# A change to a kernel

A Trainium2 kernel in Tile for eight cores. Each change is traced through the code before it is run; then its result is given, and at the end why.

## The inputs

From the reference program:

~~~python
D_MODEL = 1024
BATCH = 1
SEQ = 256
DEPTH = 2
N_A = DEPTH // 2
N_B = DEPTH - N_A
GLA_HEADS = 4
GLA_KD = D_MODEL // 2
GLA_VD = D_MODEL
GLA_DK = GLA_KD // GLA_HEADS
GLA_DV = GLA_VD // GLA_HEADS
GLA_RANK = 16
GLA_TAU = 16.0
GLA_CHUNK = 64
FOX_HEADS = 16
FOX_HEAD_DIM = 64
FOX_WIDTH = FOX_HEADS * FOX_HEAD_DIM
FOX_BLOCK = 128
D_FF = 2816
PLE_DIM = 256
LN_EPS = 1e-5
DEEPNORM_ALPHA = (2 * DEPTH) ** 0.25
DEEPNORM_BETA = (8 * DEPTH) ** -0.25
kernel_name = "yoco_gla_fox_macaron_deepnorm"
_drawn_inputs = setup_float32
def setup_float32(seed: int = 0) -> dict:
    key = jax.random.key(0)
    ks = jax.random.split(key, 32)
    f32 = jnp.float32
    def nrm(k, shape, fan_in, scale=1.0):
        return jax.random.normal(k, shape, f32) * (scale * fan_in ** -0.5)
    def gain(k, shape):
        return 1.0 + 0.02 * jax.random.normal(k, shape, f32)
    def bias(k, shape):
        return 0.02 * jax.random.normal(k, shape, f32)
    gla_in_width = 2 * GLA_KD + 2 * GLA_VD + GLA_RANK
    return {
        "x": jax.random.normal(ks[0], (BATCH, SEQ, D_MODEL), f32),
        "p": jax.random.normal(ks[1], (DEPTH, BATCH, SEQ, PLE_DIM), f32),
        "ffn1_w_in": nrm(ks[2], (DEPTH, D_MODEL, 2 * D_FF), D_MODEL),
        "ffn1_w_out": nrm(ks[3], (DEPTH, D_FF, D_MODEL), D_FF, DEEPNORM_BETA),
        "ln1_g": gain(ks[4], (DEPTH, D_MODEL)),
        "ln1_b": bias(ks[5], (DEPTH, D_MODEL)),
        "gla_w_in": nrm(ks[6], (N_A, D_MODEL, gla_in_width), D_MODEL),
        "gla_w_a2": nrm(ks[7], (N_A, GLA_RANK, GLA_KD), GLA_RANK),
        "gla_b_a": bias(ks[8], (N_A, GLA_KD)),
        "gla_gn_g": gain(ks[9], (N_A, GLA_VD)),
        "gla_gn_b": bias(ks[10], (N_A, GLA_VD)),
        "gla_w_o": nrm(ks[11], (N_A, GLA_VD, D_MODEL), GLA_VD, DEEPNORM_BETA),
        "fox_w_kvf": nrm(ks[12], (D_MODEL, 2 * FOX_WIDTH + FOX_HEADS), D_MODEL),
        "fox_b_f": 2.0 + 2.0 * jax.random.uniform(ks[13], (FOX_HEADS,), f32),
        "fox_w_in": nrm(ks[14], (N_B, D_MODEL, 2 * FOX_WIDTH), D_MODEL),
        "fox_w_o": nrm(ks[15], (N_B, FOX_WIDTH, D_MODEL), FOX_WIDTH, DEEPNORM_BETA),
        "ln2_g": gain(ks[16], (DEPTH, D_MODEL)),
        "ln2_b": bias(ks[17], (DEPTH, D_MODEL)),
        "ffn2_w_in": nrm(ks[18], (DEPTH, D_MODEL, 2 * D_FF), D_MODEL),
        "ffn2_w_out": nrm(ks[19], (DEPTH, D_FF, D_MODEL), D_FF, DEEPNORM_BETA),
        "ple_w_gate": nrm(ks[20], (DEPTH, D_MODEL, D_MODEL), D_MODEL),
        "ple_w_proj": nrm(ks[21], (DEPTH, PLE_DIM, D_MODEL), PLE_DIM, DEEPNORM_BETA),
        "ln3_g": gain(ks[22], (DEPTH, D_MODEL)),
        "ln3_b": bias(ks[23], (DEPTH, D_MODEL)),
    }
def setup_float32(seed=0):
    import zlib
    import numpy as np
    out = dict(_drawn_inputs(seed))
    spreads = {}
    factors = {'gla_w_a2': 2.913,
     'gla_b_a': 8.0,
     'gla_gn_g': 26.735,
     'gla_gn_b': 27.406,
     'fox_b_f': 30.576}
    for name, (base, spread) in spreads.items():
        noise = np.random.default_rng([zlib.crc32(name.encode()), seed]).standard_normal(out[name].shape)
        drawn = base * np.exp(spread * noise) if base else spread * noise
        out[name] = __import__('jax').numpy.asarray(drawn.astype(out[name].dtype))
    for name, factor in factors.items():
        out[name] = (out[name] * factor).astype(out[name].dtype)
    return out
def setup_inputs():
    return {k: jnp.asarray(v).astype(jnp.bfloat16) for k, v in setup_float32(0).items()}
~~~

## The kernel

This version passes the check below.

~~~python
import heapq
from concourse import mybir
import concourse.bass as bass
from concourse.masks import make_identity, make_lower_triangular, make_upper_triangular
G = [list(range(8))]
AF = mybir.ActivationFunctionType
OP = mybir.AluOpType
BF = mybir.dt.bfloat16
F32 = mybir.dt.float32
I32 = mybir.dt.int32
CORES = ("core_a", "core_b", "hbm")
ALPHA = 4.0 ** 0.25
EPS = 1e-5
NEG = -1.0e9
OFF = 5.5
SETL, SETS = "natural_log_exp_and_others", "silu_and_others"
def input_shard_spec():
    return {
        "ffn1_w_out": (None, CORES, None),
        "ffn2_w_out": (None, CORES, None),
        "gla_w_o": (None, CORES, None),
        "fox_w_o": (None, CORES, None),
        "gla_gn_g": (None, CORES),
        "gla_gn_b": (None, CORES),
        "ple_w_gate": (None, None, CORES),
        "ple_w_proj": (None, None, CORES),
    }
class Kernel:
    def __init__(self, tc, ins, outs):
        self.tc, self.nc, self.ins, self.out = tc, tc.nc, ins, outs[0]
    def load(self, eng, out, in_):
        ins = eng.dma_start(out=out, in_=in_)
        lst = self.loads
        if eng is self.nc.sync and self.window and len(lst) >= self.window:
            self.tc.add_manual_dep(
                ins.ins, lst[-self.window].ins.name,
                mybir.DependencyInfo(mybir.DependencyClass.Sync, mybir.DependencyReason.DATA),
                reason="load window")
        if eng is self.nc.sync:
            lst.append(ins)
        return ins
    def load_ffn(self, name, l, w, wo):
        nc, ins = self.nc, self.ins
        src = ins[name + "_w_in"][l].rearrange("(p k) n -> p k n", p=128)
        for k in range(0, 8, 2):
            self.load(nc.sync, w[:, k:k + 2, 0, 0:352], src[:, k:k + 2, bass.ds(self.pS * 352, 352)])
            self.load(nc.sync, w[:, k:k + 2, 1, 0:352], src[:, k:k + 2, bass.ds(self.pS * 352 + 2816, 352)])
        so = ins[name + "_w_out"][l]
        for b in range(2):
            self.load(nc.sync, wo[:, b, :], so[b * 128:(b + 1) * 128, :])
        self.load(nc.sync, wo[0:96, 2, :], so[256:352, :])
    def build(self):
        tc, nc, ins = self.tc, self.nc, self.ins
        self.loads, self.window = [], 8
        with tc.sbuf_pool(name="const", bufs=1) as cp, tc.sbuf_pool(name="work", bufs=2) as wp, \
                tc.psum_pool(name="psum", bufs=1) as pp:
            self.cp, self.wp, self.pp = cp, wp, pp
            T = lambda shape, dt, name: cp.tile(shape, dt, name=name)
            self.pS = nc.sync.partition_id()
            x_sb = [self.sb([128, 1024], BF, "part", h) for h in range(2)]
            for h in range(2):
                nc.scalar.dma_start(out=x_sb[h][:], in_=ins["x"][0, h * 128:(h + 1) * 128, :])
            self.ffw, self.ffo = {}, {}
            for key in ("10", "20", "11", "21"):
                self.ffw[key] = T([128, 8, 2, 352], BF, f"ffw{key}")
                self.ffo[key] = T([128, 3, 1024], BF, f"ffo{key}")
            self.load_ffn("ffn1", 0, self.ffw["10"], self.ffo["10"])
            self.lnp = T([128, 3, 2, 2, 8], BF, "lnp")
            for i in range(3):
                for j, s in enumerate("gb"):
                    nc.scalar.dma_start(out=self.lnp[:, i, j, :, :], in_=ins[f"ln{i+1}_{s}"].rearrange("l (p k) -> p l k", p=128))
            gw = ins["gla_w_in"][0].rearrange("(p k) n -> p k n", p=128)
            self.wa = T([128, 8, 16], BF, "wa")
            self.load(nc.sync, self.wa[:], gw[:, :, 3072:3088])
            self.wa2 = T([16, 128], BF, "wa2")
            self.ba = T([1, 128], BF, "ba")
            hS = self.pS // 2
            self.load(nc.sync, self.wa2[0:16, :], ins["gla_w_a2"][0][:, bass.ds(hS * 128, 128)])
            self.load(nc.sync, self.ba[:], ins["gla_b_a"][:, bass.ds(hS * 128, 128)])
            self.gn = T([128, 2], BF, "gn")
            self.load(nc.sync, self.gn[:, 0:1], ins["gla_gn_g"].rearrange("o p -> p o"))
            self.load(nc.sync, self.gn[:, 1:2], ins["gla_gn_b"].rearrange("o p -> p o"))
            self.window = 4
            self.gq = T([128, 8, 128], BF, "gq")
            self.gk = T([128, 8, 128], BF, "gk")
            self.gr = T([128, 8, 128], BF, "gr")
            self.gv = T([128, 8, 256], BF, "gv")
            self.load(nc.sync, self.gr[:], gw[:, :, bass.ds(self.pS * 128 + 2048, 128)])
            self.load(nc.sync, self.gq[:], gw[:, :, bass.ds(hS * 128, 128)])
            self.load(nc.sync, self.gk[:], gw[:, :, bass.ds(hS * 128 + 512, 128)])
            for k in range(0, 8, 4):
                self.load(nc.sync, self.gv[:, k:k + 4], gw[:, k:k + 4, bass.ds(hS * 256 + 1024, 256)])
            self.gwo = T([128, 1024], BF, "gwo")
            self.load(nc.sync, self.gwo[:], ins["gla_w_o"][0])
            self.wgate = T([128, 2, 1024], BF, "wgate")
            self.wproj = T([128, 2, 256], BF, "wproj")
            self.p_sb = T([128, 2, 2, 256], BF, "p_sb")
            self.load(nc.sync, self.p_sb[:].rearrange("t l h n -> t (l h) n"), ins["p"].rearrange("l o (h t) n -> t (l o h) n", t=128))
            self.load(nc.sync, self.wproj[:], ins["ple_w_proj"].rearrange("l (p k) n -> p l (k n)", p=128))
            self.load(nc.sync, self.wgate[:, 0], ins["ple_w_gate"][0].rearrange("(p k) n -> p (k n)", p=128))
            self.load_ffn("ffn2", 0, self.ffw["20"], self.ffo["20"])
            fk = ins["fox_w_kvf"].rearrange("(p k) n -> p k n", p=128)
            fi = ins["fox_w_in"][0].rearrange("(p k) n -> p k n", p=128)
            self.fk = T([128, 8, 128], BF, "fk")
            self.fv = T([128, 8, 130], BF, "fv")
            self.fq = T([128, 8, 128], BF, "fq")
            self.fg = T([128, 8, 128], BF, "fg")
            self.fwo = T([128, 1024], BF, "fwo")
            self.bfr = T([128, 2], BF, "bfr")
            self.load(nc.sync, self.fv[:, :, 128:130], fk[:, :, bass.ds(self.pS * 2 + 2048, 2)])
            self.load(nc.sync, self.fv[:, :, 0:128], fk[:, :, bass.ds(self.pS * 128 + 1024, 128)])
            self.load(nc.sync, self.fk[:], fk[:, :, bass.ds(self.pS * 128, 128)])
            self.load(nc.sync, self.bfr[:], ins["fox_b_f"][bass.ds(self.pS * 2, 2)].unsqueeze(0).to_broadcast([128, 2]))
            self.load_ffn("ffn1", 1, self.ffw["11"], self.ffo["11"])
            self.load(nc.sync, self.fq[:], fi[:, :, bass.ds(self.pS * 128, 128)])
            self.load(nc.sync, self.fg[:], fi[:, :, bass.ds(self.pS * 128 + 1024, 128)])
            self.load(nc.sync, self.fwo[:], ins["fox_w_o"][0])
            self.load(nc.sync, self.wgate[:, 1], ins["ple_w_gate"][1].rearrange("(p k) n -> p (k n)", p=128))
            self.load_ffn("ffn2", 1, self.ffw["21"], self.ffo["21"])
            self.pV = nc.vector.partition_id()
            self.pT = nc.tensor.partition_id()
            warm = T([128, 512], BF, "warm")
            nc.vector.memset(warm[:], 0.0)
            self.ident = T([128, 128], BF, "ident")
            make_identity(nc, self.ident[:])
            self.ident2 = T([128, 3, 128], BF, "ident2")
            identf = T([128, 128], F32, "identf")
            nc.vector.tensor_copy(identf[:], self.ident[:])
            hi = float(1.4140625)
            nc.vector.tensor_scalar(self.ident2[:, 0, :], identf[:], hi, None, op0=OP.mult)
            nc.vector.tensor_scalar(self.ident2[:, 1, :], identf[:], ALPHA - hi, None, op0=OP.mult)
            nc.vector.tensor_scalar(self.ident2[:, 2, :], identf[:], 0.5, None, op0=OP.mult)
            self.own = T([128, 2, 128], BF, "own")
            nc.vector.memset(self.own[:], 0.0)
            nc.vector.tensor_copy(self.own[:, bass.ds(self.pV // 4, 1), :], self.ident2[:, 2:3, :])
            self.sel = T([128, 16], BF, "sel")
            self.selw = T([128, 4, 16], F32, "selw")
            iv = identf[:].rearrange("p (j t) -> p j t", t=16)
            nc.vector.tensor_tensor(self.selw[:], iv[:, 0:4, :], iv[:, 4:8, :], op=OP.add)
            nc.vector.tensor_tensor(self.selw[:, 0:2, :], self.selw[:, 0:2, :], self.selw[:, 2:4, :], op=OP.add)
            nc.vector.tensor_tensor(self.sel[:], self.selw[:, 0, :], self.selw[:, 1, :], op=OP.add)
            self.ones = T([128, 128], BF, "ones")
            nc.vector.memset(self.ones[:], 1.0 / 1024.0)
            self.one = T([1, 128], BF, "one")
            nc.vector.memset(self.one[:], 1.0)
            self.eps = T([128, 1], F32, "eps")
            nc.vector.memset(self.eps[:], EPS)
            self.zeros = T([128, 64], BF, "zeros")
            nc.vector.memset(self.zeros[:], 0.0)
            self.tri = T([128, 256], BF, "tri")
            nc.gpsimd.memset(self.tri[:], 1.0)
            nc.gpsimd.affine_select(out=self.tri[:, 0:128], in_=self.tri[:, 0:128], compare_op=OP.is_ge, fill=0.0,
                                    base=0, pattern=[[1, 128]], channel_multiplier=-1)
            self.neg = T([128, 128], BF, "neg")
            nc.gpsimd.memset(self.neg[:], 0.0)
            nc.gpsimd.affine_select(out=self.neg[:], in_=self.neg[:], compare_op=OP.is_ge, fill=NEG,
                                    base=0, pattern=[[-1, 128]], channel_multiplier=1)
            self.rmask = T([128, 128], F32, "rmask")
            nc.gpsimd.memset(self.rmask[:], 1.0)
            nc.gpsimd.memset(self.rmask[:, 0:1], 0.0)
            nc.gpsimd.memset(self.rmask[:, 64:65], 0.0)
            self.jV = (self.pV % 2) * 128
            self.lnf = T([128, 3, 2, 2, 8], F32, "lnf")
            nc.vector.tensor_scalar(self.lnf[:, :, 0], self.lnp[:, :, 0], 0.375, None, op0=OP.mult)
            nc.vector.tensor_copy(self.lnf[:, :, 1], self.lnp[:, :, 1])
            self.gnf = T([128, 2], F32, "gnf")
            self.bff = T([128, 2], F32, "bff")
            self.a2a = [[T([128, 1024], BF, f"a2a{s}_{h}") for h in range(2)] for s in range(6)]
            self.ag = [[T([128, 8, 128], BF, f"ag{s}_{h}") for h in range(2)] for s in range(6)]
            shared = [t[:] for s in range(6) for h in range(2) for t in (self.a2a[s][h], self.ag[s][h])]
            self.kT = T([128, 256], BF, "kT")
            self.vS = [T([128, 128], BF, f"vS{h}") for h in range(2)]
            self.nl = T([128, 2, 2, 2], BF, "nl")
            self.fl = T([128, 2, 2], F32, "fl")
            self.gstate = T([128, 256], BF, "gstate")
            self.wz = T([128, 8, 128], BF, "wz")
            self.stage = [0, 0]
            E = mybir.EngineType
            with tc.collective(replica_groups=G, shared_outs=shared, sems=24) as cc:
                self.cc = cc
                with tc.manual_schedule(engines={E.PE, E.Activation, E.DVE, E.Pool}):
                    nc.scalar.preload_act_table_set(SETS)
                    wps = self.ps([128, 512], F32, "warmp", "T")
                    for i in range(7):
                        nc.tensor.matmul(wps[:], warm[:, 0:128], warm[:], start=True, stop=True)
                    self.x0 = []
                    self.xown = [None, None]
                    for h in range(2):
                        x0 = T([128, 8, 128], BF, f"x0T{h}")
                        for k4 in range(2):
                            ps = self.ps([128, 4, 128], BF, "xtp", f"{'XZ'[k4]}{h}")
                            for k in range(4):
                                nc.tensor.transpose(ps[:, k, :], x_sb[h][:, k4 * 4 + k::8], self.ident[:])
                            if k4 == 0:
                                nc.vector.tensor_copy(x0[:, 0:4, :], ps[:])
                            else:
                                nc.scalar.copy(x0[:, 4:8, :], ps[:])
                        xo = T([128, 16, 8], BF, f"xown{h}")
                        nc.vector.tensor_copy(xo[:].rearrange("p t k -> p k t"), x0[:, :, bass.ds(self.pV * 16, 16)])
                        self.x0.append(x0)
                        self.xown[h] = xo
                    self.xs = [(lambda k, h=h: self.x0[h][:, k, :]) for h in range(2)]
                    self.merge([self.half(0), self.half(1), self.prep()], [0.0, OFF + 1.9, 6.0])
    def merge(self, gens, starts):
        q = [(s, i) for i, s in enumerate(starts)]
        heapq.heapify(q)
        while q:
            t, i = heapq.heappop(q)
            try:
                dt = next(gens[i])
                heapq.heappush(q, (t + dt, i))
            except StopIteration:
                pass
    def prep(self):
        nc = self.nc
        nc.gpsimd.tensor_copy(self.gnf[:], self.gn[:])
        nc.gpsimd.tensor_copy(self.bff[:], self.bfr[:])
        tp = self.ps([16, 8, 128], BF, "wtp", "T")
        for k in range(8):
            nc.tensor.transpose(tp[:, k, :], self.wa[:, k, :], self.ident[:])
        waT = self.sb([16, 8, 128], BF, "waT", 0)
        nc.vector.tensor_copy(waT[:], tp[:])
        yield 0.8
        for z in range(2):
            wp = self.ps([128, 4, 128], F32, "wzp", "T")
            for k in range(4):
                nc.tensor.matmul(wp[:, k, :], waT[:, z * 4 + k, :], self.wa2[0:16, :], start=True, stop=True)
            nc.scalar.copy(self.wz[:, z * 4:z * 4 + 4, :], wp[:])
            yield 0.8
    def half(self, h):
        yield from self.ffn(h, "10", first=True)
        if h == 1:
            self.nc.scalar.preload_act_table_set(SETL)
        yield from self.reduce_ln(h, 0, 0, 0)
        yield from self.gla(h)
        if h == 1:
            self.nc.scalar.preload_act_table_set(SETS)
        yield from self.reduce_ln(h, 1, 1, 0)
        yield from self.ffn(h, "20", ple=0)
        yield from self.reduce_ln(h, 2, 2, 0)
        yield from self.ffn(h, "11", kvf=True)
        yield from self.reduce_ln(h, 3, 0, 1)
        yield from self.fox(h)
        if h == 1:
            self.nc.scalar.preload_act_table_set(SETS)
        yield from self.reduce_ln(h, 4, 1, 1)
        yield from self.ffn(h, "21", ple=1)
        yield from self.reduce_ln(h, 5, 2, 1)
        yield from self.store(h)
    def ps(self, shape, dt, name, tag):
        return self.pp.tile(shape, dt, name=name, tag=tag, bufs=1)
    def sb(self, shape, dt, name, h):
        return self.wp.tile(shape, dt, name=name, tag=name + f"_{h}", bufs=1)
    def ffn(self, h, key, ple=None, first=False, kvf=False):
        nc = self.nc
        w, wo, xs = self.ffw[key], self.ffo[key], self.xs[h]
        sil, hT = [None] * 3, [None] * 3
        M = (128, 128, 96)
        sil = [self.sb([128, 128], F32, f"sil{b}", h) for b in range(3)]
        hT = [self.sb([128, 128], BF, f"hT{b}", h) for b in range(3)]
        def up(ps, j, b, k, start, stop):
            c = slice(b * 128, b * 128 + M[b])
            nc.tensor.matmul(ps[0:M[b], j, :], w[:, k, 0, c], xs(k), start=start, stop=False)
            nc.tensor.matmul(ps[0:M[b], j + 1, :], w[:, k, 1, c], xs(k), start=False, stop=stop)
        def act(ps, j, b):
            m = M[b]
            nc.scalar.activation(sil[b][0:m], ps[0:m, j, :], AF.Silu)
            nc.vector.scalar_tensor_tensor(hT[b][0:m], sil[b][0:m], 0.5, ps[0:m, j + 1, :], op0=OP.mult, op1=OP.mult)
        if first and h == 0:
            X = self.ps([128, 4, 128], F32, "ffx", f"X{h}")
            Z = self.ps([128, 2, 128], F32, "ffz", f"Z{h}")
            for k in range(8):
                up(Z, 0, 1, k, k == 0, k == 7)
                for b in ((0, 2) if k < 7 else (2, 0)):
                    up(X, b, b, k, k + b == 0, k == 7 and b == 0)
                if k % 2:
                    yield 1.0
            act(Z, 0, 1)
            act(X, 0, 0)
            yield 0.6
            act(X, 2, 2)
            order = (1, 0, 2)
        else:
            for b in range(3):
                ps = self.ps([128, 2, 128], F32, "ffx", f"{'XZX'[b]}{h}")
                for k in range(8):
                    up(ps, 0, b, k, k == 0, k == 7)
                act(ps, 0, b)
                yield 0.9
            order = (0, 1, 2)
        if ple is not None:
            pl = self.ple(h, ple)
            yield 0.3
        if kvf:
            self.kvf_f(h)
        Y = [self.ps([128, 512], F32, f"Y{n}", f"Y{n}") for n in range(2)]
        for i, b in enumerate(order):
            if i == 2 and ple is not None:
                for n in range(2):
                    nc.tensor.matmul(Y[n][:, bass.ds((self.pT % 4) * 128, 128)], self.own[:, n, :], pl[:], start=False, stop=False)
            for n in range(2):
                nc.tensor.matmul(Y[n][:], hT[b][0:M[b]], wo[0:M[b], b, n * 512:(n + 1) * 512], start=(i == 0), stop=(i == 2))
            yield 0.45
        if kvf and h == 1:
            nc.scalar.preload_act_table_set(SETL)
        yield from self.evac_send(h, Y)
        if kvf:
            self.kvf(h)
    def ple(self, h, l):
        nc = self.nc
        xs = self.xs[h]
        pT = self.sb([128, 2, 128], BF, "pT", h)
        tp = self.ps([128, 2, 128], BF, "ptp", "T")
        for kb in range(2):
            nc.tensor.transpose(tp[:, kb, :], self.p_sb[:, l, h, kb::2], self.ident[:])
        nc.vector.tensor_copy(pT[:], tp[:])
        zp = self.ps([128, 2, 128], F32, "zp", "T")
        for k in range(8):
            nc.tensor.matmul(zp[:, 0, :], xs(k), self.wgate[:, l, k * 128:(k + 1) * 128], start=(k == 0), stop=(k == 7))
        for kb in range(2):
            nc.tensor.matmul(zp[:, 1, :], pT[:, kb, :], self.wproj[:, l, kb * 128:(kb + 1) * 128], start=(kb == 0), stop=(kb == 1))
        th = self.sb([128, 128], F32, "plth", h)
        nc.scalar.activation(th[:], zp[:, 0, :], AF.Tanh, scale=0.5)
        pl = self.sb([128, 128], BF, "pl", h)
        nc.vector.scalar_tensor_tensor(pl[:], th[:], 1.0, zp[:, 1, :], op0=OP.add, op1=OP.mult)
        return pl
    def evac_send(self, h, Y):
        nc, cc = self.nc, self.cc
        s = self.stage[h]
        part = self.sb([128, 1024], BF, f"part", h)
        nc.vector.tensor_copy(part[:, 0:512], Y[0][:])
        nc.scalar.copy(part[:, 512:1024], Y[1][:])
        sem = cc.sems[(s * 2 + h) * 2]
        recv = self.a2a[s][h]
        n = cc.remote_dma_broadcast_einops(recv[:], part[:], remote_sem=sem, rearrange="R (S t) f -> S (R t) f")
        cc.wait_inc(sem, n, acquire=[recv[:]])
        yield 0.6
    def reduce_ln(self, h, s, i, l):
        nc, cc = self.nc, self.cc
        recv = self.a2a[s][h]
        S = self.ps([128, 160], F32, "lnS", "S")
        xo = self.xown[h][:].rearrange("p t k -> p (t k)")
        nc.tensor.matmul(S[:, 0:128], self.ident2[:, 0, :], xo, start=True, stop=False)
        nc.tensor.matmul(S[:, 0:128], self.ident2[:, 1, :], xo, start=False, stop=False)
        yield 1.4
        for k in range(8):
            nc.tensor.matmul(S[:, k:128:8], recv[:, k::8], self.sel[:], start=False, stop=(k == 7))
        yield 0.3
        rr = self.sb([128, 2, 128], BF, "rr", h)
        nc.vector.tensor_copy(rr[:, 0, :], S[:, 0:128])
        nc.vector.tensor_tensor(rr[:, 1, :], S[:, 0:128], rr[:, 0, :], op=OP.mult)
        yield 0.5
        st = S[:, 128:160].rearrange("p (a t) -> p a t", a=2)
        for k in range(8):
            nc.tensor.matmul(st, self.ones[:], rr[:, :, k::8], start=(k == 0), stop=(k == 7))
        yield 0.4
        bc = lambda a: a.unsqueeze(2).to_broadcast([128, 16, 8])
        bk = lambda a: a.unsqueeze(1).to_broadcast([128, 16, 8])
        q = self.sb([128, 6, 16], F32, "lnq", h)
        t0, v, y0, t, w, p = (q[:, j, :] for j in range(6))
        y = self.sb([128, 16], F32, "lny", h)
        d = self.sb([128, 16, 8], F32, "lnd", h)
        dg = self.sb([128, 16, 8], F32, "lndg", h)
        mu = self.sb([128, 16], F32, "lnmu", h)
        nc.vector.tensor_copy(mu[:], st[:, 0])
        nc.vector.tensor_tensor(t0, mu[:], mu[:], op=OP.mult)
        nc.vector.scalar_tensor_tensor(v, st[:, 1], EPS, t0, op0=OP.add, op1=OP.subtract)
        nc.vector.tensor_tensor(d[:], S[:, 0:128].rearrange("p (t k) -> p t k", k=8), bc(mu[:]), op=OP.subtract)
        yield 0.5
        nc.vector.tensor_scalar(y0.bitcast(I32), v.bitcast(I32), -0.5, 1597463007.0, op0=OP.mult, op1=OP.add)
        nc.vector.tensor_tensor(t, y0, y0, op=OP.mult)
        nc.vector.tensor_tensor(dg[:], d[:], bk(self.lnf[:, i, 0, l, :]), op=OP.mult)
        nc.vector.tensor_tensor(w, t, v, op=OP.mult)
        yield 0.6
        nc.vector.scalar_tensor_tensor(p, w, -10.0 / 3.0, w, op0=OP.add, op1=OP.mult)
        nc.vector.scalar_tensor_tensor(y[:], p, 5.0, y0, op0=OP.add, op1=OP.mult)
        yield 0.4
        nc.vector.tensor_tensor(d[:], dg[:], bc(y[:]), op=OP.mult)
        xn = self.cp.tile([128, 16, 8], BF, name=f"xn{s}_{h}")
        nc.vector.tensor_tensor(xn[:], d[:], bk(self.lnf[:, i, 1, l, :]), op=OP.add)
        self.xown[h] = xn
        sem = cc.sems[(s * 2 + h) * 2 + 1]
        ev = self.ag[s][h]
        n = cc.remote_dma_broadcast_einops(ev[:], xn[:].rearrange("p t k -> p (t k)"), remote_sem=sem, repeat="R p f -> S p R f")
        cc.wait_inc(sem, n, acquire=[ev[:]])
        evf = ev[:].rearrange("p r f -> p (r f)")
        self.xs[h] = lambda k: evf[:, k::8]
        self.stage[h] = s + 1
        yield 0.6 + 1.4
    def softplus_na(self, src, shape, h, name):
        nc = self.nc
        a = self.sb(shape, F32, name + "a", h)
        nc.scalar.activation(a[:], src, AF.Abs)
        nc.scalar.activation(a[:], a[:], AF.Exp, scale=-1.0)
        nc.scalar.activation(a[:], a[:], AF.Ln, bias=1.0)
        return a
    def gla(self, h):
        nc, xs = self.nc, self.xs[h]
        X, Z, TT = f"X{h}", f"Z{h}", "T"
        zr = self.ps([128, 2, 128], F32, "zr", X)
        nc.tensor.matmul(zr[:, 0, :], self.ba[:], self.one[:], start=True, stop=False)
        for k in range(8):
            nc.tensor.matmul(zr[:, 0, :], self.wz[:, k, :], xs(k), start=False, stop=False)
        for k in range(8):
            nc.tensor.matmul(zr[:, 1, :], self.gr[:, k, :], xs(k), start=False, stop=(k == 7))
        yield 0.95
        la = self.sb([128, 2, 128], F32, "la", h)
        a = self.softplus_na(zr[:], [128, 2, 128], h, "gl")
        qkv = self.ps([128, 4, 128], F32, "gqk", Z)
        qk, vp = qkv[:, 0:2, :], qkv[:, 2:4, :].rearrange("p a b -> p (a b)")
        for k in range(8):
            nc.tensor.matmul(qk[:, 0, :], self.gq[:, k, :], xs(k), start=(k == 0), stop=False)
        for k in range(8):
            nc.tensor.matmul(qk[:, 1, :], self.gk[:, k, :], xs(k), start=False, stop=(k == 7))
        yield 0.9
        for k in range(8):
            nc.tensor.matmul(vp, xs(k), self.gv[:, k, :], start=(k == 0), stop=(k == 7))
        nc.vector.scalar_tensor_tensor(la[:], zr[:], 0.0, a[:], op0=OP.min, op1=OP.subtract)
        yield 0.4
        c = self.sb([128, 128], F32, "gc", h)
        nc.vector.tensor_tensor_scan(c[:], self.rmask[:], la[:, 0, :], 0.0, op0=OP.mult, op1=OP.add)
        sg = self.sb([128, 128], F32, "gsg", h)
        nc.scalar.activation(sg[:], la[:, 1, :], AF.Exp)
        yield 0.4
        E = [self.sb([128, 128], F32, f"gE{j}", h) for j in range(3)]
        l16 = self.sb([128, 2], F32, "gl16", h)
        nc.vector.tensor_scalar(l16[:], c[:, 63::64], 1.0 / 16, None, op0=OP.mult)
        v = self.sb([128, 256], BF, "gv", h)
        nc.vector.tensor_copy(v[:], vp)
        nc.scalar.activation(E[0][:], c[:], AF.Exp, scale=1.0 / 16)
        nc.scalar.activation(E[1][:], c[:], AF.Exp, scale=-1.0 / 16)
        yield 0.45
        nchunk = 2 if h == 0 else 1
        for j in range(nchunk):
            nc.scalar.activation(E[2][:, j * 64:(j + 1) * 64], c[:, j * 64:(j + 1) * 64], AF.Exp, bias=l16[:, j:j + 1], scale=-1.0 / 16)
        qd = self.sb([128, 128], BF, "gqd", h)
        ki = self.sb([128, 128], BF, "gki", h)
        ks = self.sb([128, 128], BF, "gks", h)
        nc.vector.scalar_tensor_tensor(qd[:], qk[:, 0, :], 128.0 ** -0.5, E[0][:], op0=OP.mult, op1=OP.mult)
        nc.vector.tensor_tensor(ki[:], qk[:, 1, :], E[1][:], op=OP.mult)
        yield 0.4
        W = 64 * nchunk
        nc.vector.tensor_tensor(ks[:, 0:W], qk[:, 1, 0:W], E[2][:, 0:W], op=OP.mult)
        sr = self.sb([128, 2, 128], F32, "gsr", h)
        nc.vector.tensor_tensor(sr[:, 0, :], zr[:, 1, :], sg[:], op=OP.mult)
        at = self.ps([128, 128], F32, "gat", TT)
        nc.tensor.matmul(at[64:128, 0:64], self.zeros[:], qd[:, 0:64], start=True, stop=True)
        nc.tensor.matmul(at[0:64, 0:64], ki[:, 0:64], qd[:, 0:64], start=True, stop=True)
        nc.tensor.matmul(at[64:128, 64:128], ki[:, 64:128], qd[:, 64:128], start=True, stop=True)
        nc.tensor.matmul(at[0:64, 64:128], ks[:, 0:64], qd[:, 64:128], start=True, stop=True)
        yield 0.35
        aT = self.sb([128, 128], BF, "gaT", h)
        nc.vector.tensor_tensor(aT[:], at[:], self.tri[:, 0:128], op=OP.mult)
        if h == 1:
            q3 = self.sb([128, 64], BF, "gq3", h)
            nc.vector.tensor_scalar(q3[:], qd[:, 64:128], E[0][:, 63:64], None, op0=OP.mult)
        nc.vector.tensor_scalar(sr[:, 1, :], sr[:, 0, :], self.gnf[:, 1:2], None, op0=OP.mult)
        nc.vector.tensor_scalar(sr[:, 0, :], sr[:, 0, :], self.gnf[:, 0:1], None, op0=OP.mult)
        yield 0.3
        o = self.ps([128, 256], F32, "go", X)
        nc.tensor.matmul(o[:], aT[:], v[:], start=True, stop=(h == 0))
        if h == 1:
            nc.tensor.matmul(o[0:64, :], qd[:, 0:64], self.gstate[:], start=False, stop=True)
            nc.tensor.matmul(o[64:128, :], q3[:], self.gstate[:], start=False, stop=True)
        yield 0.35
        bs = self.sb([128, 6], F32, "gbs", h)
        nc.vector.bn_stats(bs[:], o[:])
        mv = self.sb([128, 2], F32, "gmv", h)
        nc.vector.bn_aggr(mv[:], bs[:])
        yield 0.6
        y = self.sb([128, 1], F32, "gny", h)
        nc.scalar.activation(y[:], mv[:, 1:2], AF.Ln, bias=self.eps[:])
        nc.scalar.activation(y[:], y[:], AF.Exp, scale=-0.5)
        yield 0.6
        on = self.sb([128, 128], BF, "gon", h)
        nc.vector.tensor_scalar(on[:], o[:, bass.ds(self.jV, 128)], mv[:, 0:1], y[:], op0=OP.subtract, op1=OP.mult)
        yield 0.3
        tp = self.ps([128, 128], BF, "gtp", TT)
        nc.tensor.transpose(tp[:], on[:], self.ident[:])
        yield 0.2
        t1 = self.sb([128, 128], F32, "gt1", h)
        nc.vector.tensor_tensor(t1[:], tp[:], sr[:, 0, :], op=OP.mult)
        og = self.sb([128, 128], BF, "gog", h)
        nc.vector.tensor_tensor(og[:], t1[:], sr[:, 1, :], op=OP.add)
        yield 0.55
        Y = [self.ps([128, 512], F32, f"Y{n}", f"Y{n}") for n in range(2)]
        for n in range(2):
            nc.tensor.matmul(Y[n][:], og[:], self.gwo[:, n * 512:(n + 1) * 512], start=True, stop=True)
        yield 0.45
        yield from self.evac_send(h, Y)
        if h == 0:
            kst = self.sb([128, 128], BF, "gkst", h)
            nc.vector.tensor_scalar(kst[:, 0:64], ks[:, 0:64], E[0][:, 127:128], None, op0=OP.mult)
            nc.vector.tensor_copy(kst[:, 64:128], ks[:, 64:128])
            tk = self.ps([128, 128], BF, "gtk", TT)
            nc.tensor.transpose(tk[:], kst[:], self.ident[:])
            kT = self.sb([128, 128], BF, "gkT", h)
            nc.vector.tensor_copy(kT[:], tk[:])
            gs = self.ps([128, 256], F32, "gs", Z)
            nc.tensor.matmul(gs[:], kT[:], v[:], start=True, stop=True)
            nc.vector.tensor_copy(self.gstate[:], gs[:])
    def kvf_f(self, h):
        nc, xs = self.nc, self.xs[h]
        fp = self.ps([128, 2], F32, "ffp", "T")
        for k in range(8):
            nc.tensor.matmul(fp[:], xs(k), self.fv[:, k, 128:130], start=(k == 0), stop=(k == 7))
        nc.vector.tensor_tensor(self.fl[:, h, :], fp[:], self.bff[:], op=OP.add)
    def kvf(self, h):
        nc, xs = self.nc, self.xs[h]
        if h == 1:
            a = self.softplus_na(self.fl[:], [128, 2, 2], h, "fl_")
            lf = self.sb([128, 2, 2], F32, "lf", h)
            nc.vector.scalar_tensor_tensor(lf[:], self.fl[:], 0.0, a[:], op0=OP.min, op1=OP.subtract)
            nc.vector.tensor_scalar(self.nl[:, :, :, 0], lf[:], -1.0, None, op0=OP.mult)
            nc.vector.scalar_tensor_tensor(self.nl[:, :, :, 1], lf[:], -1.0, self.nl[:, :, :, 0], op0=OP.mult, op1=OP.subtract)
        kv = self.ps([128, 256], F32, "fkv", f"Z{h}")
        for k in range(8):
            nc.tensor.matmul(kv[:, 128:256], xs(k), self.fv[:, k, 0:128], start=(k == 0), stop=False)
        for k in range(8):
            nc.tensor.matmul(kv[:, 0:128], self.fk[:, k, :], xs(k), start=False, stop=(k == 7))
        nc.scalar.copy(self.vS[h][:], kv[:, 128:256])
        nc.scalar.copy(self.kT[:, h * 128:(h + 1) * 128], kv[:, 0:128])
    def fox(self, h):
        nc, xs = self.nc, self.xs[h]
        nk = 128 * (h + 1)
        nl = self.nl
        qg = self.ps([128, 2, 128], F32, "fqg", "T")
        for k in range(8):
            nc.tensor.matmul(qg[:, 0, :], self.fq[:, k, :], xs(k), start=(k == 0), stop=(k == 7))
        qT = self.sb([128, 128], BF, "fqT", h)
        nc.vector.tensor_scalar(qT[:], qg[:, 0, :], 0.125, None, op0=OP.mult)
        Ls = [self.ps([128, 256], F32, f"fL{e}", f"{'XZ'[e]}{h}") for e in range(2)]
        kw = dict(start=False, stop=False)
        for e in range(2):
            L = Ls[e]
            nc.tensor.matmul(L[:, 0:nk], nl[:, 0, e, 0:1].to_broadcast([128, 128]), self.tri[:, 0:nk], start=True, stop=False)
            nc.tensor.matmul(L[:, 0:nk], nl[:, 0, e, 1:2].to_broadcast([128, 128]), self.tri[:, 0:nk], **kw)
            if h == 1:
                for z in range(2):
                    nc.tensor.matmul(L[:, 128:256], nl[:, 1, e, z:z + 1].to_broadcast([128, 128]), self.tri[:, 0:128], **kw)
            nc.tensor.matmul(L[:, nk - 128:nk], self.ident[:], self.neg[:], **kw)
        for e in range(2):
            nc.tensor.matmul(Ls[e][:, 0:nk], qT[e * 64:(e + 1) * 64, :], self.kT[e * 64:(e + 1) * 64, 0:nk], start=False, stop=True)
        yield 1.3
        for k in range(8):
            nc.tensor.matmul(qg[:, 1, :], self.fg[:, k, :], xs(k), start=(k == 0), stop=(k == 7))
        nm = self.sb([128, 2], F32, "fnm", h)
        for e in range(2):
            nc.vector.tensor_reduce(nm[:, e:e + 1], Ls[e][:, 0:nk], axis=mybir.AxisListType.X, op=OP.max, negate=True)
        yield 0.4
        P = [self.sb([128, 256], BF, f"fP{e}", h) for e in range(2)]
        rs = [self.sb([128, 1], F32, f"frs{e}", h) for e in range(2)]
        rc = [self.sb([128, 1], F32, f"frc{e}", h) for e in range(2)]
        Pn = [self.sb([128, 256], BF, f"fPn{e}", h) for e in range(2)]
        for e in range(2):
            nc.scalar.activation(P[e][:, 0:nk], Ls[e][:, 0:nk], AF.Exp, bias=nm[:, e:e + 1], accum_out=rs[e][:])
        yield 0.6
        for e in range(2):
            nc.vector.reciprocal(rc[e][:], rs[e][:])
            nc.vector.tensor_scalar(Pn[e][:, 0:nk], P[e][:, 0:nk], rc[e][:], None, op0=OP.mult)
        yield 0.4
        nb = nk // 128
        tp = self.ps([128, 2, nb, 128], BF, "ftp", f"X{h}")
        PT = self.sb([128, 2, nb, 128], BF, "fPT", h)
        for e in range(2):
            for b in range(nb):
                nc.tensor.transpose(tp[:, e, b, :], Pn[e][:, b * 128:(b + 1) * 128], self.ident[:])
        nc.vector.tensor_copy(PT[:], tp[:])
        a = self.softplus_na(qg[:, 1, :], [128, 128], h, "fg_")
        lg = self.sb([128, 128], F32, "flg", h)
        nc.vector.scalar_tensor_tensor(lg[:], qg[:, 1, :], 0.0, a[:], op0=OP.min, op1=OP.subtract)
        sg = self.sb([128, 128], F32, "fsg", h)
        nc.scalar.activation(sg[:], lg[:], AF.Exp)
        yield 0.6
        oT = self.ps([128, 128], F32, "foT", f"Z{h}")
        for e in range(2):
            for b in range(nb):
                nc.tensor.matmul(oT[e * 64:(e + 1) * 64, :], self.vS[b][:, e * 64:(e + 1) * 64], PT[:, e, b, :], start=(b == 0), stop=(b == nb - 1))
        yield 0.3
        og = self.sb([128, 128], BF, "fog", h)
        nc.vector.tensor_tensor(og[:], sg[:], oT[:], op=OP.mult)
        yield 0.35
        Y = [self.ps([128, 512], F32, f"Y{n}", f"Y{n}") for n in range(2)]
        for n in range(2):
            nc.tensor.matmul(Y[n][:], og[:], self.fwo[:, n * 512:(n + 1) * 512], start=True, stop=True)
        yield 0.45
        yield from self.evac_send(h, Y)
    def store(self, h):
        nc, xs = self.nc, self.xs[h]
        o = self.sb([128, 128, 8], BF, "part", h)
        for z in range(2):
            ps = self.ps([128, 4, 128], BF, "stp", f"{'XZ'[z]}{h}")
            for k in range(4):
                nc.tensor.transpose(ps[:, k, :], xs(z * 4 + k), self.ident[:])
            dst = o[:, :, z * 4:z * 4 + 4].rearrange("t p k -> t k p")
            if z == 0:
                nc.vector.tensor_copy(dst, ps[:])
            else:
                nc.scalar.copy(dst, ps[:])
        nc.sync.dma_start(out=self.out[0, h * 128:(h + 1) * 128, :], in_=o[:].rearrange("t p k -> t (p k)"))
        yield 1.0
def kernel(tc, ins, outs):
    Kernel(tc, ins, outs).build()
~~~

## The check

Each version is built for the chip and then run in the instruction-level simulator with its race detector on. The run must end, and the outputs must be finite and agree with the reference within bounds. A version can fail by a data race, a semaphore race, a deadlock, NaN or inf, wrong values, a read of memory that it has not written, or a refusal by the build. The simulator fills memory that was never written with NaN and refuses most reads of bytes that still belong to an earlier tile. Tile gives a tile its slot at its first write; tiles of one tag take their slots in the order in which the code first writes them, while other ready work may be reordered; a deadlock over slots is found when the kernel is built.

## Change 1, to the kernel above

~~~diff
--- before.py
+++ after.py
@@ -58,17 +58,18 @@
             T = lambda shape, dt, name: cp.tile(shape, dt, name=name)
             self.pS = nc.sync.partition_id()
             x_sb = [self.sb([128, 1024], BF, "part", h) for h in range(2)]
-            for h in range(2):
-                nc.scalar.dma_start(out=x_sb[h][:], in_=ins["x"][0, h * 128:(h + 1) * 128, :])
+            self.x_sb = x_sb
+            nc.scalar.dma_start(out=x_sb[0][:], in_=ins["x"][0, 0:128, :])
             self.ffw, self.ffo = {}, {}
             for key in ("10", "20", "11", "21"):
                 self.ffw[key] = T([128, 8, 2, 352], BF, f"ffw{key}")
                 self.ffo[key] = T([128, 3, 1024], BF, f"ffo{key}")
             self.load_ffn("ffn1", 0, self.ffw["10"], self.ffo["10"])
+            nc.scalar.dma_start(out=x_sb[1][:], in_=ins["x"][0, 128:256, :])
             self.lnp = T([128, 3, 2, 2, 8], BF, "lnp")
             for i in range(3):
-                for j, s in enumerate("gb"):
-                    nc.scalar.dma_start(out=self.lnp[:, i, j, :, :], in_=ins[f"ln{i+1}_{s}"].rearrange("l (p k) -> p l k", p=128))
+                for j, c in enumerate("gb"):
+                    self.load(nc.sync, self.lnp[:, i, j, :, :], ins[f"ln{i+1}_{c}"].rearrange("l (p k) -> p l k", p=128))
             gw = ins["gla_w_in"][0].rearrange("(p k) n -> p k n", p=128)
             self.wa = T([128, 8, 16], BF, "wa")
             self.load(nc.sync, self.wa[:], gw[:, :, 3072:3088])
@@ -117,6 +118,10 @@
             self.load(nc.sync, self.fwo[:], ins["fox_w_o"][0])
             self.load(nc.sync, self.wgate[:, 1], ins["ple_w_gate"][1].rearrange("(p k) n -> p (k n)", p=128))
             self.load_ffn("ffn2", 1, self.ffw["21"], self.ffo["21"])
+            E = mybir.EngineType
+            ORD = {E.PE, E.Activation, E.DVE, E.Pool}
+            man = tc.manual_schedule(engines=ORD)
+            man.__enter__()
             self.pV = nc.vector.partition_id()
             self.pT = nc.tensor.partition_id()
             warm = T([128, 512], BF, "warm")
@@ -161,8 +166,6 @@
             nc.gpsimd.memset(self.rmask[:, 64:65], 0.0)
             self.jV = (self.pV % 2) * 128
             self.lnf = T([128, 3, 2, 2, 8], F32, "lnf")
-            nc.vector.tensor_scalar(self.lnf[:, :, 0], self.lnp[:, :, 0], 0.375, None, op0=OP.mult)
-            nc.vector.tensor_copy(self.lnf[:, :, 1], self.lnp[:, :, 1])
             self.gnf = T([128, 2], F32, "gnf")
             self.bff = T([128, 2], F32, "bff")
             self.a2a = [[T([128, 1024], BF, f"a2a{s}_{h}") for h in range(2)] for s in range(6)]
@@ -175,32 +178,16 @@
             self.gstate = T([128, 256], BF, "gstate")
             self.wz = T([128, 8, 128], BF, "wz")
             self.stage = [0, 0]
-            E = mybir.EngineType
+            man.__exit__(None, None, None)
             with tc.collective(replica_groups=G, shared_outs=shared, sems=24) as cc:
                 self.cc = cc
-                with tc.manual_schedule(engines={E.PE, E.Activation, E.DVE, E.Pool}):
+                with tc.manual_schedule(engines=ORD):
                     nc.scalar.preload_act_table_set(SETS)
                     wps = self.ps([128, 512], F32, "warmp", "T")
-                    for i in range(7):
+                    for i in range(4):
                         nc.tensor.matmul(wps[:], warm[:, 0:128], warm[:], start=True, stop=True)
-                    self.x0 = []
-                    self.xown = [None, None]
-                    for h in range(2):
-                        x0 = T([128, 8, 128], BF, f"x0T{h}")
-                        for k4 in range(2):
-                            ps = self.ps([128, 4, 128], BF, "xtp", f"{'XZ'[k4]}{h}")
-                            for k in range(4):
-                                nc.tensor.transpose(ps[:, k, :], x_sb[h][:, k4 * 4 + k::8], self.ident[:])
-                            if k4 == 0:
-                                nc.vector.tensor_copy(x0[:, 0:4, :], ps[:])
-                            else:
-                                nc.scalar.copy(x0[:, 4:8, :], ps[:])
-                        xo = T([128, 16, 8], BF, f"xown{h}")
-                        nc.vector.tensor_copy(xo[:].rearrange("p t k -> p k t"), x0[:, :, bass.ds(self.pV * 16, 16)])
-                        self.x0.append(x0)
-                        self.xown[h] = xo
-                    self.xs = [(lambda k, h=h: self.x0[h][:, k, :]) for h in range(2)]
-                    self.merge([self.half(0), self.half(1), self.prep()], [0.0, OFF + 1.9, 6.0])
+                    self.x0, self.xown, self.xs = [None, None], [None, None], [None, None]
+                    self.merge([self.half(0), self.half(1), self.prep()], [0.0, OFF + 0.5, 6.5])
     def merge(self, gens, starts):
         q = [(s, i) for i, s in enumerate(starts)]
         heapq.heapify(q)
@@ -213,13 +200,14 @@
                 pass
     def prep(self):
         nc = self.nc
-        nc.gpsimd.tensor_copy(self.gnf[:], self.gn[:])
-        nc.gpsimd.tensor_copy(self.bff[:], self.bfr[:])
+        nc.vector.tensor_scalar(self.lnf[:, :, 0], self.lnp[:, :, 0], 0.375, None, op0=OP.mult)
+        nc.vector.tensor_copy(self.lnf[:, :, 1], self.lnp[:, :, 1])
         tp = self.ps([16, 8, 128], BF, "wtp", "T")
         for k in range(8):
             nc.tensor.transpose(tp[:, k, :], self.wa[:, k, :], self.ident[:])
         waT = self.sb([16, 8, 128], BF, "waT", 0)
         nc.vector.tensor_copy(waT[:], tp[:])
+        nc.vector.tensor_copy(self.gnf[:], self.gn[:])
         yield 0.8
         for z in range(2):
             wp = self.ps([128, 4, 128], F32, "wzp", "T")
@@ -228,6 +216,22 @@
             nc.scalar.copy(self.wz[:, z * 4:z * 4 + 4, :], wp[:])
             yield 0.8
     def half(self, h):
+        nc, T = self.nc, lambda shape, dt, name: self.cp.tile(shape, dt, name=name)
+        x0 = T([128, 8, 128], BF, f"x0T{h}")
+        self.x0[h] = x0
+        for k4 in range(2):
+            ps = self.ps([128, 4, 128], BF, "xtp", f"{'XZ'[k4]}{h}")
+            for k in range(4):
+                nc.tensor.transpose(ps[:, k, :], self.x_sb[h][:, k4 * 4 + k::8], self.ident[:])
+            if k4 == 0:
+                nc.vector.tensor_copy(x0[:, 0:4, :], ps[:])
+            else:
+                nc.scalar.copy(x0[:, 4:8, :], ps[:])
+        self.xs[h] = lambda k: x0[:, k, :]
+        yield 0.5
+        xo = T([128, 16, 8], BF, f"xown{h}")
+        nc.vector.tensor_copy(xo[:].rearrange("p t k -> p k t"), x0[:, :, bass.ds(self.pV * 16, 16)])
+        self.xown[h] = xo
         yield from self.ffn(h, "10", first=True)
         if h == 1:
             self.nc.scalar.preload_act_table_set(SETL)
@@ -501,6 +505,8 @@
             nc.vector.tensor_copy(self.gstate[:], gs[:])
     def kvf_f(self, h):
         nc, xs = self.nc, self.xs[h]
+        if h == 0:
+            nc.vector.tensor_copy(self.bff[:], self.bfr[:])
         fp = self.ps([128, 2], F32, "ffp", "T")
         for k in range(8):
             nc.tensor.matmul(fp[:], xs(k), self.fv[:, k, 128:130], start=(k == 0), stop=(k == 7))
~~~

### Trace

1. Hunks in order.
- Setup loads: `x_sb[1]` is fetched after the ffn1 loads; the six `lnp` loads move from the scalar queue to `self.load(nc.sync, ...)`; `self.x_sb` is stored.
- `man.__enter__()` / `man.__exit__` put the constant setup under a manual schedule of PE, Activation, DVE and Pool.
- The `lnf` writes leave setup.
- Warm-up matmuls fall from 7 to 4; the x0 transposes leave the preamble; starts become `[0.0, OFF + 0.5, 6.5]`.
- `prep`: the two `lnf` writes arrive, `gnf` is copied by DVE, the `bff` copy leaves.
- `half`: x0 transposes (PSUM tags X/Z of the half), a `yield 0.5`, then `xown`.
- `kvf_f`: `bff` is copied at h == 0.

2. Setup loads. Each `lnp` load still writes its own slice `[:, i, j, :, :]`, from the same `ln{i+1}_{c}` source. Does the load window hang? `lst[-self.window]` always names an earlier load on the same queue, and every destination is a const tile with no slot to wait for, so no cycle. `x_sb` uses tags `part_0` and `part_1`; the next writer of each tag is `evac_send`, traced after the transposes that read `x_sb`. No trouble there.

3. Early manual schedule. `ident` is made before `identf` reads it, `ident2` before `own`, `selw` before `sel`. Nothing between `__enter__` and `__exit__` now reads `lnp`. The in-order streams meet no unwritten operand.

4. Are `lnf`, `gnf`, `wz` and `bff` traced as written before they are read? This needs the `merge` clock.
- Half 0: t=0 transposes; 0.5 `xown` and ffn; four yields of 1.0 reach 4.5; `act` then 0.6 gives 5.1; three of 0.45 give 6.45; `evac_send` 0.6 gives 7.05, where `reduce_ln` starts.
- It reads `lnf[:, i, 0, l, :]` after 1.4+0.3+0.5+0.4+0.5, so at 10.15. `prep` writes `lnf` and `gnf` at 6.5, and `wz` at 7.3 and 8.1. gla(0) starts at 13.15.
- `bff` is written in `kvf_f(0)` just before the add that reads it; `kvf_f(1)` comes later.

All are written first. The DVE copies have legal SBUF operands, and `self.xs[h]` and `self.xown[h]` are set before `ffn` and `reduce_ln` use them.

5. Half 1: starts at 5.5+0.5 = 6.0; `xown` and ffn at 6.5; three yields of 0.9 give 9.2; three of 0.45 give 10.55; 0.6 gives 11.15, where `reduce_ln` starts. The lag behind half 0 at this point is 11.15 − 7.05 = 4.1. Before the change half 0 reached it at 4.0+0.6+1.35+0.6 = 6.55 and half 1 at 7.4+2.7+1.35+0.6 = 12.05, a lag of 5.5. Both halves then have equal yields, so the lag stays at 4.1. The question is whether tags common to both halves, each `bufs=1`, still keep apart: S, Y0, Y1 and T.

6. Tag S: `lnS` lives from the start of `reduce_ln` until `d` is written 2.6 later. Half 0 holds it 7.05 to 9.65, half 1 11.15 to 13.75; half 0's next starts at 7.05+6.1+7.8 = 20.95, and half 1's next at 25.05, after half 0's ends at 23.55. Clear there. Tags Y0/Y1: half 0 uses them 5.1 to 6.45, half 1 9.2 to 10.55; in gla, half 0 19.9 to 20.35, half 1 24.0 to 24.45. Clear as well.

7. Tag T in the first part: `wtp` at 6.5 and `wzp` at 7.3 and 8.1 are each consumed in the segment that fills them. In gla, `gat` is filled and then read across a yield:
`at = self.ps([128, 128], F32, "gat", TT)` ... `yield 0.35` ... `nc.vector.tensor_tensor(aT[:], at[:], ...)`.
The yields before it are 0.95+0.9+0.4+0.4+0.45+0.4 = 3.5. Half 0: gla at 13.15, `gat` filled at 16.65 and read at 17.0, while half 1 is in `reduce_ln` (11.15 to 17.25). Half 0's `gtp` is filled at 19.15 and read at 19.35. Half 1 enters gla at 17.25, so its `gat` is filled at 20.75 and read at 21.10.

8. Does half 0 touch T between 20.75 and 21.10? After `aT` at gla+3.85 its yields are 0.3, 0.35, 0.6, 0.6, 0.3, 0.2, 0.55, 0.45, then `evac_send` 0.6, giving gla+7.8 = 20.95. On resuming there at h == 0 it runs
`tk = self.ps([128, 128], BF, "gtk", TT)`, `nc.tensor.transpose(tk[:], kst[:], self.ident[:])`, `nc.vector.tensor_copy(kT[:], tk[:])`.
So 20.75 < 20.95 < 21.10: `gtk` falls inside the life of half 1's `gat`. The margins are 0.2 and 0.15, far above rounding in the sums.

9. Follow the waits.
- PE order: half 1's `gat` matmuls (20.75), the `tk` transpose (20.95), later work.
- DVE order: `kst`, `kT` copy from `tk`, `gstate` copy, then at 21.10 half 1's `aT`, which reads `gat`.
- T has one slot. The `tk` transpose is the first write of the next T tile, so it needs `gat` released, which needs the `aT` read.
- `aT` sits behind `nc.vector.tensor_copy(kT[:], tk[:])` on DVE, whose order is fixed by `manual_schedule(engines=ORD)`; that copy needs the transpose.

The cycle is tk → gat release → aT → kT copy → tk. No reordering can break it, since DVE and PE are both in the manual set. With the lag of 5.5, half 1's `gat` was filled at 21.95 with `gtk` already done at 20.45, so the old start kept them apart.

10. Remaining places, briefly. The activation order changes with the lag, but half 1's preload of SETL at 11.15 still precedes half 0's softplus at 13.15, and half 1's last Silu is traced at 8.3, before it. `fqg` also holds T for 2.7 in fox; half 0 holds it 48.85 to 51.55, and half 1's `kvf_f` is at 7.05+33.75+4.1 = 44.9, with its own `fqg` at 52.95, so no second overlap there.

11. Weighing. Loads, constants and moved writes hold up. The one fault is the shared single-slot T tag: half 0's `gtk` is traced between the write and read of half 1's `gat`, and the in-order DVE stream closes a ring of waits. It is certain on every schedule and independent of data, and the build should meet it before anything runs. The forecast is a deadlock over slots.

Verdict before the run: it deadlocks (chance of passing: 3 in 100).

### Result

The version deadlocked.

~~~text
concourse.bass_interp.DeadlockException: Deadlock detected!
Tile gtk_779 (needed by I-780, InstMatmult from kernel.py::500) is waiting for a slot of tag 'T' of pool 'psum' (bufs=1); all of that tag's slots are held by gat_771.
If the tiles on a line above must be live at the same time, raise bufs= for their tag or give some of them another tag.
Core 0, ins I-782, InstTensorCopy from kernel.py::502 deadlocked waiting for instruction I-780, InstMatmult from kernel.py::500 to complete in instruction I-782
Core 0, ins I-784, InstMatmult from kernel.py::504 deadlocked waiting for instruction I-782, InstTensorCopy from kernel.py::502 to complete in instruction I-784
Core 0, ins I-784, InstMatmult from kernel.py::504 deadlocked waiting for instruction I-780, InstMatmult from kernel.py::500 to start in instruction I-784
Core 0, ins I-785, InstTensorCopy from kernel.py::505 deadlocked waiting for instruction I-784, InstMatmult from kernel.py::504 to complete in instruction I-785
Core 0, ins I-785, InstTensorCopy from kernel.py::505 deadlocked waiting for instruction I-782, InstTensorCopy from kernel.py::502 to start in instruction I-785
Core 0, ins I-787, InstMatmult from kernel.py::347 deadlocked waiting for instruction I-784, InstMatmult from kernel.py::504 to start in instruction I-787
Core 0, ins I-788, InstMatmult from kernel.py::348 deadlocked waiting for instruction I-787, InstMatmult from kernel.py::347 to start in instruction I-788
Core 0, ins I-790, InstTensorTensor from kernel.py::457 deadlocked waiting for instruction I-785, InstTensorCopy from kernel.py::505 to start in instruction I-790
Core 0, ins I-792, InstTensorScalarPtr from kernel.py::460 deadlocked waiting for instruction I-790, InstTensorTensor from kernel.py::457 to start in instruction I-792
Core 0, ins I-793, InstTensorScalarPtr from kernel.py::461 deadlocked waiting for instruction I-792, InstTenso
~~~

## Trying a fix

Steps 8 and 9 found this fault: I-780 is the `tk` transpose awaiting T's slot, gat_771 its holder, I-782 the `kT` copy, and I-790 half 1's `aT` behind it. The repair needs another bank for `gtk`; Z0 is dead after `ks` until `gs`.

~~~diff
--- before.py
+++ after.py
@@ -497,5 +497,5 @@
             nc.vector.tensor_scalar(kst[:, 0:64], ks[:, 0:64], E[0][:, 127:128], None, op0=OP.mult)
             nc.vector.tensor_copy(kst[:, 64:128], ks[:, 64:128])
-            tk = self.ps([128, 128], BF, "gtk", TT)
+            tk = self.ps([128, 128], BF, "gtk", Z)
             nc.tensor.transpose(tk[:], kst[:], self.ident[:])
             kT = self.sb([128, 128], BF, "gkT", h)
~~~

`gtk` no longer waits for `gat`. In Z0, `qkv` was last read for `v` and `ks`; `gs` follows the `kT` copy it needs anyway. PSUM stays at eight tags. With lag 4.1, half 0's T spans (16.65-17.0, 19.15-19.35, 48.85-51.55) miss half 1's (20.75-21.1, 23.25-23.45, 52.95-55.65), S and Y spans stay apart, and `gstate` is traced at 20.95, before its read at 21.4. What remains is a hidden fault in the early manual schedule, judged unlikely. Chance of passing: 88 in 100.

The patched version passed the check.

The pass confirms that `gtk` in tag `Z` removes the ring and that the rest of the change meets the check beside it, though no hunk was tested alone; the patched version was not run on a chip. It cures the fault and keeps `OFF + 0.5`. It gives up no overlap: `kst` already comes after the last reads of half 0's `qkv`. Tag `X` would serve too, since `on` has read `go` by then.

## Why change 1 failed

The rule, from the check's text, is that tiles of one tag take their slots in the order in which the code first writes them, and `T` has one slot. With a DVE order fixed by `manual_schedule`, the read that frees the slot must not stand behind work that waits for it. Before the change the start at `OFF + 1.9` protected these lines: `gtk` came at 20.45, and half 1's `gat` at 21.65.

On a chip. The build stops while the instructions are being ordered, so no program exists and nothing reaches a chip.

The trace in hindsight. Steps 7 to 9 decided it, and the message confirms their ring.

Two numbers are false, with no effect on the verdict. Step 9 says half 1's `gat` under the old starts "was filled at 21.95": 12.05 + 6.1 + 3.5 is 21.65, still after `gtk` at 20.45. Step 10 puts "half 0's softplus at 13.15": `softplus_na` stands after `yield 0.95`, so 14.10; the preload at 11.15 still precedes it.

The failing build ran none of the constants, moved writes and loads of steps 2 to 4. The patched version keeps them all and passed, which bears those steps out for this check.

To carry over. When a start offset or a yield of interleaved generators changes under a manual schedule, recompute for every single-slot tag shared by both whether one generator's first write falls between the other's first write and last read, including blocks traced after a send such as the `gtk` one. Where it does, ask whether that last read stands behind work that waits for the first write; if it does, the waits close a ring.
